# A change to a kernel

A Trainium2 kernel in raw Bass. Each change is traced through the code before it is run; then its result is given, and at the end why.

## The inputs

From the reference program:

~~~python
D_MODEL = 1024
BATCH = 1
SEQ = 256
DEPTH = 2
N_HEADS = 16
HEAD_DIM = D_MODEL // N_HEADS
ATTN_W = N_HEADS * HEAD_DIM
DIL_PAIRS = ((128, 1), (512, 4), (2048, 16))
N_DIL = len(DIL_PAIRS)
BLOCK = 128
KV_RANK = 256
N_IDX_HEADS = 8
IDX_DIM = 64
TOPK_MAX = 256
N_MEM = 256
N_CROSS_HEADS = 4
CROSS_HEAD_DIM = 64
CROSS_WIDTH = N_CROSS_HEADS * CROSS_HEAD_DIM
REL_BUCKETS = 32
REL_MAX_DIST = 2048
D_FF_DENSE = 2816
N_EXPERTS = 8
TOP_K_EXPERTS = 2
D_FF_EXPERT = 3584
RMS_EPS = 1e-6
NEG_INF = -1e30
A_IN = N_DIL * ATTN_W + 2 * ATTN_W + CROSS_WIDTH
B_IN = ATTN_W + KV_RANK + N_IDX_HEADS * IDX_DIM + IDX_DIM + N_IDX_HEADS + CROSS_WIDTH
OUT_IN = ATTN_W + CROSS_WIDTH
N_EVEN = (DEPTH + 1) // 2
N_ODD = DEPTH // 2
kernel_name = "hybrid_dilated_dsa_moe_decoder"
_drawn_inputs = setup_inputs
def setup_inputs(seed: int = 0) -> dict:
    key = jax.random.key(seed)
    ks = iter(jax.random.split(key, 32))
    nrm = lambda shape, fan_in: jax.random.normal(next(ks), shape, jnp.float32) * (fan_in ** -0.5)
    gain = lambda shape: 1.0 + 0.02 * jax.random.normal(next(ks), shape, jnp.float32)
    D = D_MODEL
    return {
        "x": jax.random.normal(next(ks), (BATCH, SEQ, D), jnp.float32),
        "mem": jax.random.normal(next(ks), (BATCH, N_MEM, D), jnp.float32),
        "rel_bias": 0.2 * jax.random.normal(next(ks), (REL_BUCKETS, N_HEADS), jnp.float32),
        "mem_norm": gain((D,)),
        "final_norm": gain((D,)),
        "mixer_norm": gain((DEPTH, D)),
        "ffn_norm": gain((DEPTH, D)),
        "w_mem_kv": nrm((DEPTH, D, 2 * CROSS_WIDTH), D),
        "w_out": nrm((DEPTH, OUT_IN, D), OUT_IN),
        "even_w_in": nrm((N_EVEN, D, A_IN), D),
        "even_w_gate": nrm((N_EVEN, D, D_FF_DENSE), D),
        "even_w_up": nrm((N_EVEN, D, D_FF_DENSE), D),
        "even_w_down": nrm((N_EVEN, D_FF_DENSE, D), D_FF_DENSE),
        "odd_w_in": nrm((N_ODD, D, B_IN), D),
        "odd_kv_norm": gain((N_ODD, KV_RANK)),
        "odd_w_uk": nrm((N_ODD, KV_RANK, N_HEADS, HEAD_DIM), KV_RANK),
        "odd_w_uv": nrm((N_ODD, KV_RANK, N_HEADS, HEAD_DIM), KV_RANK),
        "odd_w_router": nrm((N_ODD, D, N_EXPERTS), D),
        "odd_w_gate": nrm((N_ODD, N_EXPERTS, D, D_FF_EXPERT), D),
        "odd_w_up": nrm((N_ODD, N_EXPERTS, D, D_FF_EXPERT), D),
        "odd_w_down": nrm((N_ODD, N_EXPERTS, D_FF_EXPERT, D), D_FF_EXPERT),
    }
def setup_inputs(seed=0):
    import zlib
    import numpy as np
    out = dict(_drawn_inputs(seed))
    spreads = {}
    factors = {'mem_norm': 4.842, 'final_norm': 2.879, 'odd_kv_norm': 3.261}
    for name, (base, spread) in spreads.items():
        noise = np.random.default_rng([zlib.crc32(name.encode()), seed]).standard_normal(out[name].shape)
        drawn = base * np.exp(spread * noise) if base else spread * noise
        out[name] = __import__('jax').numpy.asarray(drawn.astype(out[name].dtype))
    for name, factor in factors.items():
        out[name] = (out[name] * factor).astype(out[name].dtype)
    return out
~~~

## The kernel

This version passes the check below. Parts that the changes do not touch are left out, as marked.

~~~python
import math
from contextlib import ExitStack
import numpy as np
import concourse.bass as bass
from concourse import mybir
F32 = mybir.dt.float32
F32R = mybir.dt.float32r
I32 = mybir.dt.int32
U32 = mybir.dt.uint32
ALU = mybir.AluOpType
ACT = mybir.ActivationFunctionType
P = 128
D = 1024
DC = D // P
SEQ = 256
TT = SEQ // P
# ... lines 17 to 53 left out
G_MEM, G_MIX0, G_FFN0, G_MIX1, G_FFN1, G_KV, G_N = 0, 8, 16, 24, 32, 40, 42
# ... lines 55 to 106 left out
class Units:
    def __init__(self):
        self.slot, self.previous, self.loads, self.at = [], [], [], {}
        last, loaded = [None] * SLOTS, [0] * SLOTS
# ... lines 111 to 133 left out
        add(("router", 0), SLOTS - 1)
        self.count = len(self.slot)
U = Units()
# ... lines 137 to 139 left out
def along(i, first, values):
    if isinstance(i, int):
# ... lines 142 to 170 left out
    last = PAIRS // 2 - 3
# ... lines 172 to 180 left out
def build(nc, x, mem, rel_bias, gains, final_norm, consts, w_mem_kv, w_out, even_w_in, even_w_gate,
# ... lines 182 to 206 left out
    with ExitStack() as ctx:
        def sb(name, shape, dt=F32):
            return ctx.enter_context(nc.sbuf_tensor(name, shape, dt))
        def sem(name):
            return ctx.enter_context(nc.semaphore(name))
        ps = ctx.enter_context(nc.psum_tensor("ps", [P, 8, 512], F32))
# ... lines 213 to 219 left out
        X = sb("X", [P, TT, D])
        XH = sb("XH", [P, TT, D])
# ... lines 222 to 226 left out
        gn = sb("gn", [P, G_N])
# ... lines 228 to 259 left out
        ss, ms, sd, rstd = (small[:, i:i + 2] for i in (0, 2, 4, 6))
# ... lines 261 to 276 left out
        g_hi = m_hi[:, 0:4, :].rearrange("p c n -> p (c n)").rearrange("p (c n) -> p c n", c=DC)
        g_lo = m_lo[:, 0:4, :].rearrange("p c n -> p (c n)").rearrange("p (c n) -> p c n", c=DC)
# ... lines 279 to 282 left out
        picked = XH[:, 0, :]
# ... lines 284 to 288 left out
        xT = XH[:, :, :].rearrange("p t d -> p (t d)").rearrange("p (c n) -> p c n", c=DC)
# ... lines 290 to 305 left out
        s_con, s_rel, s_idn, s_gns, s_one = map(sem, ("consts_in", "rel_in", "ident_in", "gains_in", "one_ready"))
        s_x, s_mem = ([sem(f"{n}{t}_in") for t in range(TT)] for n in ("x", "mem"))
        s_e, s_eb, s_scrw, s_bias, s_bm = map(sem, ("rel_rows", "rel_rows_sb", "rows_out", "bias_in", "bias_masked"))
        s_ss, s_ms, s_sd, s_rstd, s_xh, s_ntr, s_nhi, s_nlo = map(
            sem, ("sum_squares", "mean_square", "root", "rstd", "normalised", "norm_turned", "norm_hi", "norm_lo"))
        s_nma = sem("mean_square_part")
        s_gs, s_us, s_gc, s_uc = map(sem, ("gate_summed", "up_summed", "gate_half_copied", "up_half_copied"))
        s_xrow, s_diag, s_rb, s_rbe, s_gr = map(
            sem, ("routed_rows", "rstd_diagonal", "rstd_spread", "rstd_spread_sb", "gate_scaled"))
        s_xr, s_row0 = map(sem, ("residual_added", "row_quarter_complete"))
        s_raw = [sem(f"raw_in{s}") for s in range(SLOTS)]
        s_hi, s_lo, s_used = map(sem, ("unit_hi", "unit_lo", "unit_used"))
        names = ("evacuated", "turned_v", "values", "scores", "scores_read", "masked", "max", "exp",
                 "added", "summed", "third_left", "third_read", "probs", "probs_turned", "probsT", "mixed", "mix_hi", "mix_lo", "dve_rden")
        s_at = [{n: sem(f"{n}{l}") for n in names} for l in range(2)]
        s_me = sem("mem_evacuated")
        s_plo = sem("unit_lo_by_pool")
        s_fs, s_fh, s_fhi, s_fa = map(sem, ("ffn_silu", "ffn_hidden", "ffn_hidden_hi", "ffn_hidden_lo"))
        s_wi, s_qie, s_wie = map(sem, ("idx_weights_turned", "idx_qk_sb", "idx_weights_sb"))
        s_cch, s_ctr, s_chi, s_clo, s_isc, s_rl, s_acc, s_sel, s_tk = map(
            sem, ("latent_chain", "latent_turned", "latent_hi", "latent_lo", "idx_scores", "idx_relu", "idx_added",
                  "keys_chosen", "topk_chain"))
# ... lines 328 to 333 stand in the diff
            sem, ("pick_ready", "gathered", "tokens_hi", "tokens_lo", "put_turned", "putT"))
        s_added, s_turn = map(sem, ("sums_settled", "pool_turn"))
        s_im, s_idx, s_saved, s_rows, s_put, s_xback, s_now = map(
            sem, ("index_summed", "index_ready", "rows_saved", "rows_fetched", "rows_added", "x_back", "row_now_set"))
        s_silu, s_h, s_ht, s_ehi, s_elo, s_y, s_cmb, s_xadd = map(
            sem, ("silu_done", "hidden", "hidden_turned", "hidden_hi", "hidden_lo", "y_out", "combined", "x_added"))
        s_fin, s_out, s_fgin = map(sem, ("final", "stored", "final_gain_in"))
        s_yt, s_qss, s_fma, s_fms, s_fsd, s_frs, s_fg = map(
            sem, ("last_y_half", "quarter_squares", "final_mean_part", "final_mean", "final_root", "final_rstd",
                  "gained"))
        NORM_MEM, NORM_MIX0, NORM_FFN0, NORM_MIX1, NORM_FFN1, NORM_END = range(6)
        GCOL = (G_MEM, G_MIX0, G_FFN0, G_MIX1, G_FFN1)
        QT = 2 * TT
        PLAIN = (NORM_FFN0, NORM_FFN1)
        XH_AT = {NORM_MEM: 0, NORM_MIX0: QT, NORM_MIX1: 2 * QT}
        XR = {NORM_MIX0: 0, NORM_FFN0: QT, NORM_MIX1: 2 * QT, NORM_FFN1: 3 * QT}
        def views(pair, hh):
            n0 = SEQ if pair.cross else P
            w = n0 + SEQ
            o = 512 * hh if pair.nbr == 1 else 0
# ... lines 354 to 367 left out
        def value_bank(pair):
            return ps[:, 5 if pair.l == 0 else 2, 0:SEQ]
        def one_bank(pair):
            return pair.kind == "even" or pair.gs[-1] >= LATE
        def turned(pair, hh):
            return ps[:, 5 if hh == 0 or one_bank(pair) else 7, :]
        def probs(pair, hh):
            if pair.kind == "even":
                return (pn[:, 0:CAUSAL], pr[:, 0:CAUSAL])[hh]
            return pr[:, 512 * hh:512 * hh + (512 if pair.cross else CAUSAL)]
        def probs_turned(pair, hh):
            second = selm[:, :] if pair.kind == "even" else zq[:, 0:512]
            return (pts[:, :], second)[hh]
        def norm_bank(c):
            return ps[:, (0, 1, 5, 6)[c % 4], 0:SEQ]
        def mem_bank(l, values):
            return ps[:, ((3, 4), (2, 7))[l][values], :]
        def out_banks(t):
            return (ps[:, 2:4, :], ps[:, 4:8:3, :])[t]
# ... lines 387 to 392 stand in the diff
            return RC * P if pair.kind == "odd" and m > 0 else UNIT
        def ring_slot(i):
            return (i + 3) % RING
        def outs(split_unit, now, place):
            if isinstance(now.g, int):
                keys = late_units(now.l) + [("ffn", n) for n in range(4 if now.l == 0 else 0)]
                first = sum(n for (l, g, k), n in LATE_AT.items() if l == now.l and (g, k) < (now.g, place))
                for key in keys[first:first + LATE_AT.get((now.l, now.g, place), 0)]:
                    split_unit(0, 0, [U.at[key]])
        block = ctx.enter_context(nc.Block())
        @block.sync
        def _(sp):
            def load(i, first, units, src, n=UNIT):
                prev = [U.previous[u] for u in units]
                if prev[0] is not None:
                    sp.wait_ge(s_lo, along(i, first, [p + 1 for p in prev]))
                slot = U.slot[units[0]]
                dst = raw[slot][:, 0:n].rearrange("p (c n) -> p c n", c=src.shape[1])
                sp.dma_start(dst, src).then_inc(s_raw[slot], 16)
# ... lines 412 to 437 left out
            for t in range(TT):
                sp.dma_start(XH[:, t, :], mem_d[:, t, :]).then_inc(s_mem[t], 16)
# ... lines 440 to 442 left out
            for t in range(TT):
                sp.dma_start(X[:, t, :], x_d[:, t, :]).then_inc(s_x[t], 16)
# ... lines 445 to 483 left out
            load(0, 0, [U.at[("router", 0)]], w_router, NARROW)
# ... lines 485 to 508 left out
            sp.dma_start(X[:, :, :], sum_rows[0:SEQ, :].rearrange("(t p) d -> p t d", p=P)).then_inc(s_xback, 16)
            for t in range(TT):
                sp.wait_ge(s_fin, 2 * t + 2)
                sp.dma_start(out_d[:, t, :], XH[:, t, :]).then_inc(s_out, 16)
            sp.wait_ge(s_out, 16 * TT)
        @block.gpsimd
        def _(pool):
            pool.dma_start(gn[:, :], gains).then_inc(s_gns, 16)
# ... lines 517 to 536 left out
                    nc.gpsimd.tensor_tensor(bmp[:, par, :, b, :], bias[:, bass.ds(2 * g, 2), :],
                                            m.broadcast_to([P, 2, 256]), ALU.add).then_inc(s_bm, 1)
            mask_pair(0, 0, True)
            u = U.at[("pair", 0, 1, NBR + 1)]
            mask_pair(1, 1, True)
            pool.wait_ge(s_raw[U.slot[u]], 16 * U.loads[u])
            skew(4, HEADS)
            pool.wait_ge(s_bias, 16 * 2 * (P // COPIES))
            with pool.Fori(1, PAIRS // 2) as i:
                for par in range(2):
                    mask_pair(2 * i + par, par, False)
            for g in range(2):
                for m in range(3):
                    u = U.at[("pair", 1, g, m)]
                    slot, n = U.slot[u], width(pair_at(1, g), m)
                    pool.wait_ge(s_hi, u + 1)
                    nc.gpsimd.tensor_tensor(w_lo[:, slot, 0:n], raw[slot][:, 0:n], w_hi[:, slot, 0:n].bitcast(F32),
                                            ALU.subtract).then_inc(s_plo, 1)
            def save(rows, tile, count):
                pool.dma_start(rows[0:SEQ, :].rearrange("(t p) d -> p t d", p=P), tile[:, :, :]).then_inc(s_saved, 16)
# ... lines 557 to 566 stand in the diff
            pool.sem_inc(s_added, 1)
            pool.wait_ge(s_tab, 1)
            n_pass = pool.value_load(itab[0:1, 0:1], min_val=EXPERTS, max_val=NPASS)
            with pool.Fori(0, n_pass) as p:
                pool.wait_ge(s_y, p + 1)
                pool.wait_ge(s_now, p + 1)
                pool.sem_inc(s_turn, 1)
                pool.indirect_dma_start(sum_rows, bass.IndirectOffsetOnAxis(ap=row_now[:, 0:1], axis=0), ysb, None,
                                        compute_op=ALU.add).then_inc(s_put, 16)
                pool.wait_ge(s_put, 16 * p + 16)
                pool.sem_inc(s_added, 1)
                pool.wait_ge(s_idx, p + 2)
                pool.sem_inc(s_turn, 1)
                pool.indirect_dma_start(picked, None, token_rows,
                                        bass.IndirectOffsetOnAxis(ap=row_next[:, 0:1], axis=0)).then_inc(s_rows, 16)
            pool.wait_ge(s_fgin, 16)
            pool.wait_ge(s_xadd, 3)
            nc.gpsimd.tensor_tensor(XH[:, 1, 0:512], X[:, 1, 0:512], fin_gain[:, 0:512], ALU.mult).then_inc(s_fg, 1)
        @block.tensor
        def _(pe):
            mm, tr = nc.tensor.matmul, nc.tensor.transpose
            def mm3(dst, a, b, start, stop, **kw):
                mm(dst, a[0], b[0], start=start, stop=False, **kw)
                mm(dst, a[0], b[1], start=False, stop=False, **kw)
                return mm(dst, a[1], b[0], start=False, stop=stop, **kw)
# ... lines 592 to 601 left out
            def keep_warm(n, bank):
                two = h_two[:, 0, :, :].rearrange("p s n -> p (s n)")
                for _ in range(n):
                    mm(ps[:, bank, :], h_hi[:, 0, 0:P], two, start=True, stop=True)
            def norm_turn(k, chunks=range(4)):
                for c in chunks:
# ... lines 608 to 614 left out
                    for t in range(TT):
                        last = tr(norm_bank(c)[:, tok(t)], (X if k in PLAIN else XH)[:, t, c * P:(c + 1) * P], ident)
                    last.then_inc(s_ntr, 1)
            def product(dst, w, src, kc, norm=None):
# ... lines 619 to 624 left out
                last.then_inc(s_used, 1)
            def project(pair, m, norm=None):
                S = s_at[pair.l]
                n = pair.before() + m
                if not (isinstance(n, int) and n < 2):
# ... lines 630 to 645 left out
            def scores(pair):
# ... lines 647 to 654 left out
                for i in range(len(turns[0])):
                    for hh in range(2):
# ... lines 657 to 660 left out
                        last = mm(score_columns(pair, hh, t, b, b + 1)[:, 0, :], qT[r, pair.par, b, tok(t)],
# ... lines 662 to 675 left out
            def mix(pair):
# ... lines 677 to 682 left out
                for t in range(TT):
                    for hh in range(2):
                        h = slice(HD * hh, HD * hh + HD)
                        n0 = 0 if pair.cross else P * t
                        last = mm(ps[h, 6, n0:SEQ], v[:, t, h], probs_turned(pair, hh)[:, SEQ * t:SEQ * (t + 1) - n0],
# ... lines 688 to 690 left out
            def out_unit(l, ch):
# ... lines 692 to 707 left out
                last.then_inc(s_used, 1)
            def step(now, nxt, aft):
# ... lines 710 to 714 left out
                if isinstance(now.g, int) and now.g >= LATE:
# ... lines 716 to 753 left out
            for _ in range(10):
                mm(ps[:, 3, 0:SEQ], zq[:, 0:P], zq[:, 0:SEQ], start=True, stop=True)
# ... lines 756 to 758 left out
            mm(ps[0:HEADS, 2, 0:384], relb[:, :], con[0:BUCKETS, C_HOT:C_HOT + 384], start=True, stop=True).then_inc(s_e, 1)
            for n in range(8):
# ... lines 761 to 777 left out
                last.then_inc(s_used, 1)
# ... lines 779 to 783 left out
            def ffn_unit(i, first, ns, start=False, stop=False, norm=None):
# ... lines 785 to 788 left out
                if kind == "down":
# ... lines 790 to 796 left out
                    last.then_inc(s_used, 1)
# ... lines 798 to 801 left out
                for k in range(DC):
                    if norm is not None:
                        pe.wait_ge(s_nlo, DC * norm + k + 1)
                    mm(ps[:, bank, :], w[0][:, k, :], h_two[:, k, :, :].rearrange("p s n -> p (s n)"),
                       start=k == 0, stop=k == DC - 1, skip_group_check=True)
                    last = mm(ps[:, bank, 0:SEQ], w[1][:, k, :], h_hi[:, k, :], start=False, stop=k == DC - 1,
# ... lines 808 to 810 left out
                last.then_inc(s_used, 1)
# ... lines 812 to 814 left out
            mm(ps[:, 0, 0:SEQ], ones, diag, start=True, stop=True).then_inc(s_rb, 1)
# ... lines 816 to 827 left out
            def narrow(u, sb_count):
                product(ps[0:8, 7, 0:SEQ], split(0, 0, [u], DC, NARROW), HS, DC, NORM_FFN1 if sb_count == 2 else None)
# ... lines 830 to 839 left out
            def latent(n):
# ... lines 841 to 845 left out
                last.then_inc(s_used, 1)
            for h in range(IDX_HEADS):
# ... lines 848 to 853 left out
                mm(ps[:, h % 2, 0:P], qiT[r, h // 2, 0:P], kiT[r, 0:P], start=True, stop=True)
                mm(ps[:, h % 2, P:CAUSAL], qiT[r, h // 2, P:SEQ], kiT[r, :], start=True, stop=True).then_inc(s_isc, 1)
# ... lines 856 to 860 left out
                for c in range(RC):
                    for t in range(TT):
                        last = tr(ps[:, 2, c * SEQ + t * P:c * SEQ + (t + 1) * P], cN[:, t, c * P:(c + 1) * P], ident)
                last.then_inc(s_ctr, 1)
                keep_warm(8, 4)
            pe.wait_ge(s_rl, IDX_HEADS)
            pe.wait_ge(s_wie, 1)
            stream(1, behind_queries=turn_latent)
            for n, (bank, chunks) in enumerate(ROW_GROUPS):
                if n in (0, 2):
                    pe.wait_ge(s_xr, XR[NORM_FFN1] - 1 + n // 2)
                for k, c in enumerate(chunks):
                    for t in range(TT):
                        last = tr(ps[:, bank, k * SEQ + t * P:k * SEQ + (t + 1) * P], X[:, t, c * P:(c + 1) * P], ident)
                last.then_inc(s_rowt, 1)
            pe.wait_ge(s_lo, BASE)
            for n, (bank, chunks) in enumerate(ROW_GROUPS):
                pe.wait_ge((s_xta, s_xtd)[n in (1, 4)], n // 4 + 1 if n in (1, 4) else (1, None, 2, 3)[n])
                for c in chunks:
                    for t in range(TT):
# ... lines 881 to 887 stand in the diff
            mm(ps[:, 6, 8:16], ones, sel[:, 0, :], start=True, stop=False)
            mm(ps[:, 6, 8:16], tri, sel[:, 1, :], start=False, stop=True).then_inc(s_rank, 1)
            mm(ps[:, 7, 0:8], ones, sel[:, 0, :], start=True, stop=False)
            mm(ps[:, 7, 0:8], ones, sel[:, 1, :], start=False, stop=True).then_inc(s_rank, 1)
            def gather_first():
# ... lines 893 to 902 stand in the diff
                    last = tr(ps[:, gather_bank(c), (c % 4) * P:(c % 4 + 1) * P], picked[:, c * P:(c + 1) * P], ident)
                    if c % 4 == 3:
                        last.then_inc(s_gat, 1)
            def index(p):
                pe.wait_ge(s_S, p + 1)
                for t in range(TT):
                    last = mm(ps[:, 6, 0:2], Sg[:, t, :], known[:, t, :], start=(t == 0), stop=(t == TT - 1))
                last.then_inc(s_im, 1)
            def combine_last():
                pe.wait_ge(s_S, n_pass + 2)
                for t in range(TT):
                    last = tr(ps[:, 2, tok(t)], Sg[:, t, :], ident)
                last.then_inc(s_sgt, 1)
                pe.wait_ge(s_sgte, 1)
                for t in range(TT):
                    for hf in range(2):
                        if t == 0:
                            pe.wait_ge((s_y, s_yt)[hf], (n_pass + 1, 1)[hf])
                        mm(ps[:, (6, 0)[t] + hf, :], SGT[:, tok(t)], ysb[:, hf * 512:(hf + 1) * 512],
                           start=True, stop=True).then_inc(s_cmb, 1)
            def expert_unit(u, p):
# ... lines 924 to 936 left out
                else:
# ... lines 938 to 940 left out
                    for k in range(2):
                        w = tuple(a[:, slot, k * 512:(k + 1) * 512] for a in (w_hi, w_lo))
                        if FTS[j] == WIDE:
                            last = mm3(ps[:, b0 + k, :], part((g_hi, g_lo), A_, q, A_), w, q == 0, q == last_q)
                        else:
                            last = mm3(ps[:, b0, :], part((g_hi, g_lo), A_, 2 * q + k, A_), w,
                                       q == 0 and k == 0, q == last_q and k == 1)
                last.then_inc(s_used, 1)
# ... lines 949 to 958 left out
            with pe.Fori(0, n_pass) as p:
                for u in range(PASS_UNITS):
                    if u in (0, DC // 2):
                        pe.wait_ge(s_glo, 2 * p + 1 + 2 * u // DC)
# ... lines 963 to 976 left out
        def _(act):
            A = nc.scalar.activation
            def hi(i, first, units, n=UNIT):
# ... lines 980 to 982 left out
                if prev[0] is not None:
                    act.wait_ge(s_used, along(i, first, [p + 1 for p in prev]))
# ... lines 985 to 988 left out
            def norm_stats(k):
                src = XH if k == NORM_MEM else X
                if k == NORM_MEM:
                    act.wait_ge(s_one, 1)
                    A(small[:, 56:57], small[:, 57:58], ACT.Sqrt)
                elif k == NORM_MIX0:
                    act.wait_ge(s_rstd, 1)
                if k > NORM_MIX0:
                    act.wait_ge(s_con, 16)
                    A(small[:, 56:57], con[:, C_ONES:C_ONES + 1], ACT.Sqrt)
                if k == NORM_END:
                    act.wait_ge(s_xadd, TT)
                for t in range(TT):
                    if t == 1 and k in PLAIN:
                        norm_hi(k)
                    if k <= NORM_MIX0:
                        act.wait_ge((s_mem, s_x)[k][t], 16)
                        A((z, pr)[t][:, 0:D], src[:, t, :], ACT.Square, accum_out=ss[:, t:t + 1]).then_inc(s_ss, 1)
                    else:
                        for hf in range(2):
                            act.wait_ge(s_xr, XR[k] - QT + 2 * t + hf + 1)
                            if k == NORM_FFN1 and (t, hf) == (1, 1):
                                narrow_out(U.at[("router", 0)], 2)
                            q = slice(hf * 512, (hf + 1) * 512)
                            A((z, pr)[t][:, q], src[:, t, q], ACT.Square, accum_out=qss[:, t, hf:hf + 1]).then_inc(s_ss, 1)
                act.wait_ge(s_ms, k + 1)
                A(sd, ms, ACT.Sqrt).then_inc(s_sd, 1)
            def norm_hi(k, behind=None):
                act.wait_ge(s_gns, 16)
                dst = m_hi if k == NORM_MEM else h_hi
                for c in range(DC):
                    act.wait_ge(s_ntr, DC * k + c + 1)
                    A(dst[:, c, :], norm_bank(c), ACT.Copy,
                      scale=gn[:, GCOL[k] + c:GCOL[k] + c + 1]).then_inc(s_nhi, 1)
                    if behind is not None:
                        behind(c)
            def evac(pair, m):
# ... lines 1026 to 1028 left out
                act.wait_ge(s_used, along(pair.idx, pair.span[0], [u + 1 for u in pair.unit(m)]))
                if pair.gs[0] == NPAIR - 1:
                    act.wait_ge(S["scores"], 2 * (pair.g - 2) + 2)
                elif not (isinstance(pair.g, int) and pair.g < 2):
                    act.wait_ge(S["mixed"], 2 * pair.g - 1)
                if not pair.cross and m == pair.nbr + 1 and not (isinstance(pair.g, int) and pair.g < 1):
# ... lines 1035 to 1037 left out
            def exps(pair, hh):
# ... lines 1039 to 1043 left out
                for t, (a, b) in enumerate(((0, n0), (n0, n0 + SEQ))):
                    last = A(pv[:, :, a:b], zv[:, :, a:b], ACT.Exp, bias=nmx[:, hh, t:t + 1], accum_out=den[:, hh, t:t + 1])
# ... lines 1046 to 1117 left out
            def mem_out(l):
                act.wait_ge(s_used, U.at[("mem", 4 * l + 3)] + 1)
# ... lines 1120 to 1137 left out
            A(small[:, 56:57], con[:, C_ONES:C_ONES + 1], ACT.Silu)
            for n in range(4, SLOTS):
                hi(0, 0, [U.at[("ffn", n)]])
            def half_copy(i, first, ns):
# ... lines 1142 to 1145 left out
                act.wait_ge(s_used, along(i, first, [U.at[("ffn", n)] + 1 for n in ns]))
# ... lines 1147 to 1149 left out
            def silu(i, first, ns):
# ... lines 1151 to 1157 left out
                A(fsg[:, c0 % 2, :], fgr[:, c0 % 2, :], ACT.Silu).then_inc(s_fs, 1)
# ... lines 1159 to 1179 left out
            def narrow_out(u, count):
                act.wait_ge(s_used, u + 1)
                nc.scalar.copy(nar, ps[0:8, 7, 0:SEQ]).then_inc(s_nar, 1)
            act.wait_ge(s_used, U.at[("idx", IDX_KEY)] + 1)
            nc.scalar.copy(kiT[:, :], ps[:, 2, 0:SEQ])
            for j in range(2):
                act.wait_ge(s_used, U.at[("idx", IDX_Q + 2 * j + 1)] + 1)
# ... lines 1187 to 1193 left out
            for h in range(IDX_HEADS):
# ... lines 1195 to 1197 left out
                A(rl[:, h % 2, :], ps[:, h % 2, 0:CAUSAL], ACT.Relu, scale=HD ** -0.5).then_inc(s_rl, 1)
# ... lines 1199 to 1201 left out
            act.wait_ge(s_used, U.at[("idx", IDX_C + 1)] + 1)
            for t in range(TT):
                last = A((tmp, pts)[t][:, 0:RANK], ps[:, 5 + t, 0:RANK], ACT.Square, accum_out=ss[:, t:t + 1])
# ... lines 1205 to 1208 left out
            A(sd, ms, ACT.Sqrt).then_inc(s_cch, 1)
            act.wait_ge(s_wie, 2)
            for t in range(TT):
                last = A(cN[:, t, :], ps[:, 5 + t, 0:RANK], ACT.Copy, scale=rstd[:, t:t + 1])
            last.then_inc(s_cch, 1)
            act.wait_ge(s_ctr, 1)
            for c in range(RC):
                A(c_hi[:, c, :], ps[:, 2, c * SEQ:(c + 1) * SEQ], ACT.Copy, scale=gn[:, G_KV + c:G_KV + c + 1]).then_inc(s_chi, 1)
            stream(1, 3)
            def expert_hi(u, p):
# ... lines 1219 to 1221 left out
                act.wait_ge(s_used, PASS_UNITS * p + BASE + u - SLOTS + 1)
                nc.scalar.copy(w_hi[:, slot, :], ring[s][:, (u % 2) * UNIT:(u % 2 + 1) * UNIT]).then_inc(s_hi, 1)
            for u in range(3):
                expert_hi(u, 0)
            A(small[:, 56:57], con[:, C_ONES:C_ONES + 1], ACT.Sqrt)
            expert_hi(3, 0)
            def square(t, hf):
                act.wait_ge(s_xr, XR[NORM_FFN1] - QT + 2 * t + hf + 1)
                q = slice(hf * 512, (hf + 1) * 512)
                A((z, pr)[t][:, q], X[:, t, q], ACT.Square, accum_out=qss[:, t, hf:hf + 1]).then_inc(s_ss, 1)
            def row_group(n):
                bank, chunks = ROW_GROUPS[n]
                act.wait_ge(s_rowt, n + 1)
                nc.scalar.copy(xT[:, chunks[0]:chunks[-1] + 1, :],
                               ps[:, bank, 0:SEQ * len(chunks)].rearrange("p (c n) -> p c n", n=SEQ)).then_inc(s_xta, 1)
            square(0, 0)
            square(0, 1)
            for n in (0, 2, 3):
                row_group(n)
            square(1, 0)
            square(1, 1)
            act.wait_ge(s_ms, NORM_FFN1 + 1)
# ... lines 1244 to 1254 stand in the diff
                        last.then_inc(s_ghi, 1)
            def hidden_hi(j, p):
                act.wait_ge(s_ht, NT * p + j + 1)
                n = FTS[j]
                nc.scalar.copy(e_hi[:, j % 2, :, :].rearrange("p k n -> p (k n)")[:, 0:n],
                               hidden_banks(j)).then_inc(s_ehi, 1)
            def y_out(p, n=D):
                act.wait_ge(s_used, PASS_UNITS * p + BASE)
                act.wait_ge(s_now, p + 1)
                act.wait_ge(s_added, p + 1)
                A(ysb[:, 0:n], ps[:, 4:6, :].rearrange("p k n -> p (k n)")[:, 0:n], ACT.Copy,
                  scale=gate_now).then_inc(s_y, 1)
            def one_pass(p, last):
                for u in range(SLOTS, PASS_UNITS):
                    v = u - SLOTS
                    kind, j, q = ORDER[v]
                    if kind == "gate" and v == last_unit(kind, j):
                        act.wait_ge(s_used, PASS_UNITS * p + BASE + v + 1)
                        act.wait_ge(s_h, NT * p + j + 1)
                        A(esg[:, 0:FTS[j]], ps[:, 0:2, :].rearrange("p k n -> p (k n)")[:, 0:FTS[j]],
                          ACT.Silu).then_inc(s_silu, 1)
                    if v == LAST_TOKENS:
                        gathered(p + 1)
                    if v in TURN_AT:
                        hidden_hi(TURN_AT.index(v), p)
                    expert_hi(u, p)
                if not last:
                    for u in range(SLOTS):
# ... lines 1283 to 1289 stand in the diff
            n_pass = act.value_load(itab[0:1, 0:1], min_val=EXPERTS, max_val=NPASS)
            y_out(0)
            n_last = act.value_load(itab[0:1, 4:5], min_val=EXPERTS - 1, max_val=NPASS - 1)
            with act.Fori(0, n_last) as p:
                one_pass(p, False)
            one_pass(n_last, True)
            A(small[:, 56:57], con[:, C_ONES:C_ONES + 1], ACT.Sqrt)
            y_out(n_pass, D // 2)
            for t in range(TT):
                for hf in range(2):
                    act.wait_ge(s_xadd, 2 * t + hf + 1)
                    A((pr, esg)[t][:, hf * 512:(hf + 1) * 512], X[:, t, hf * 512:(hf + 1) * 512], ACT.Square,
                      accum_out=qss[:, t, hf:hf + 1]).then_inc(s_qss, 1)
                act.wait_ge(s_fms, t + 1)
                A(fsd[:, t:t + 1], fms[:, t:t + 1], ACT.Sqrt).then_inc(s_fsd, 1)
            act.wait_ge(s_frs, TT)
            act.wait_ge(s_fg, 1)
            A(XH[:, 1, 0:512], XH[:, 1, 0:512], ACT.Copy, scale=frs[:, 1:2]).then_inc(s_fin, 1)
        @block.vector
        def _(dve):
            V = nc.vector
            def rest(dst, src, lead):
                return V.tensor_tensor(dst, src, lead.bitcast(F32), ALU.subtract)
            def lo(i, first, units, n=UNIT):
# ... lines 1314 to 1322 left out
            def rest_scaled(dst, src, gain, lead):
                return V.scalar_tensor_tensor(out=dst, in0=src, scalar=gain, in1=lead.bitcast(F32),
                                              op0=ALU.mult, op1=ALU.subtract)
            def norm_root(k):
                dve.wait_ge(s_sd, k + 1)
                V.reciprocal(rstd, sd).then_inc(s_rstd, 1)
                dve.wait_ge(s_rstd, k + 1)
            def norm_rows(k):
                src = XH if k == NORM_MEM else X
                if k <= NORM_MIX0:
                    dve.wait_ge(s_ss, TT * (k + 1))
                    V.tensor_scalar(ms, ss, 1.0 / D, EPS, ALU.mult, ALU.add).then_inc(s_ms, 1)
                else:
                    n = TT * (NORM_MIX0 + 1) + QT * (k - NORM_FFN0)
                    dve.wait_ge(s_ss, n + 3)
                    V.tensor_scalar(fma, qss[:, :, 0], 1.0 / D, EPS, ALU.mult, ALU.add).then_inc(s_nma, 1)
                    dve.wait_ge(s_nma, k - NORM_MIX0)
                    dve.wait_ge(s_ss, n + 4)
                    V.scalar_tensor_tensor(out=ms, in0=qss[:, :, 1], scalar=1.0 / D, in1=fma, op0=ALU.mult,
# ... lines 1342 to 1347 left out
                for hf in range(2):
                    q = slice(hf * 512, (hf + 1) * 512)
                    for t in range(TT):
                        V.tensor_scalar(XH[:, t, q], src[:, t, q], rstd[:, t:t + 1], None, ALU.mult).then_inc(s_xh, 1)
            def norm_lo(k, behind=None):
                hi_, lo_ = (m_hi, m_lo) if k == NORM_MEM else (h_hi, h_lo)
                for c in range(DC):
                    dve.wait_ge(s_nhi, DC * k + c + 1)
                    rest_scaled(lo_[:, c, :], norm_bank(c), gn[:, GCOL[k] + c:GCOL[k] + c + 1],
# ... lines 1357 to 1359 left out
            def read_scores(pair, hh, t, b0, b1):
# ... lines 1361 to 1363 left out
                if pair.cross:
                    return V.tensor_scalar(dst, src, SCALE, None, ALU.mult)
                cols = slice(P, SEQ) if t == 0 else slice(0, SEQ)
                add = bmp[:, pair.par, hh, b0:b1, cols] if pair.l == 0 else bias[:, bass.ds(2 * pair.g + hh, 1), cols]
                return V.scalar_tensor_tensor(out=dst, in0=src, scalar=SCALE, in1=add, op0=ALU.mult, op1=ALU.add)
# ... lines 1369 to 1388 left out
            def head_probs(pair, hh):
# ... lines 1390 to 1406 left out
                for t, (a, b) in enumerate(((0, n0), (n0, n0 + SEQ))):
                    last = V.tensor_scalar(probs(pair, hh)[:, a:b], src[:, a:b], rden[:, hh, t:t + 1], None, ALU.mult)
# ... lines 1409 to 1456 left out
            def residual(n, need, banks):
                for t in range(TT):
                    for hf in range(2):
                        if (t, hf) != (1, 1):
                            dve.wait_ge(s_row0, 3 * (n - 1) + 2 * t + hf + 1)
                        else:
                            dve.wait_ge(s_used, need)
                        Xq = X[:, t, hf * 512:(hf + 1) * 512]
# ... lines 1465 to 1484 left out
            for t in range(TT):
                last = V.tensor_scalar(diag[:, t * P:(t + 1) * P], ident, rstd[:, t:t + 1], None, ALU.mult)
# ... lines 1487 to 1492 left out
            def hidden(i, first, ns):
# ... lines 1494 to 1498 left out
                dve.wait_ge(s_used, along(i, first, [U.at[("ffn", n)] + 1 for n in ns]))
                if kind == "gate":
# ... lines 1501 to 1505 left out
                    V.tensor_tensor(fgr[:, par, :], fgr[:, par, :], spread, ALU.mult).then_inc(s_gr, 1)
# ... lines 1507 to 1511 left out
                V.tensor_tensor(fh[:, par, :], fh[:, par, :], fsg[:, par, :], ALU.mult).then_inc(s_fh, 1)
                dve.wait_ge(s_fh, along(i, first, [2 * FFN[n][1] + 1 for n in ns]))
                V.tensor_tensor(fh[:, par, :], fh[:, par, :], spread, ALU.mult).then_inc(s_fh, 1)
# ... lines 1515 to 1541 left out
            V.tensor_scalar(wis, ps[:, 7, 256:272].rearrange("p (t k) -> p t k", t=TT), IDX_HEADS ** -0.5, None,
                            ALU.mult).then_inc(s_wie, 1)
            dve.wait_ge(s_wie, 1)
            tiles = ((0, P), (P, CAUSAL))
            for h in range(IDX_HEADS):
# ... lines 1547 to 1549 left out
                for t, (a, b) in enumerate(tiles):
                    w = wis[:, t, h:h + 1]
                    if h == 0:
                        last = V.tensor_scalar(scr[:, 0, a:b], rl[:, 0, a:b], w, None, ALU.mult)
                    else:
                        last = V.scalar_tensor_tensor(out=scr[:, 0, a:b], in0=rl[:, h % 2, a:b], scalar=w,
                                                      in1=scr[:, 0, a:b], op0=ALU.mult, op1=ALU.add)
# ... lines 1557 to 1561 left out
            def meanwhile(k):
                if k == 0:
                    split_by_pool(pair_at(1, 0), 0, 1, 2)
                if k == 4:
                    dve.wait_ge(s_cch, 1)
                    V.tensor_scalar(ms, ss, 1.0 / RANK, EPS, ALU.mult, ALU.add).then_inc(s_cch, 1)
                if k == 5:
                    split_by_pool(pair_at(1, 1), 0)
                    dve.wait_ge(s_cch, 3)
                    V.reciprocal(rstd, sd).then_inc(s_wie, 1)
                if k == 7:
                    dve.wait_ge(s_chi, RC)
                    for c in range(RC):
                        rest_scaled(c_lo[:, c, :], ps[:, 2, c * SEQ:(c + 1) * SEQ], gn[:, G_KV + c:G_KV + c + 1],
# ... lines 1576 to 1578 left out
            def choose_keys():
# ... lines 1580 to 1596 left out
                V.tensor_scalar(scr[:, 1 - cur, :], scr[:, cur, :], -1e35, NEG, ALU.is_gt, ALU.mult).then_inc(s_tk, 1)
# ... lines 1598 to 1602 left out
            u = U.at[("router", 0)]
            dve.wait_ge(s_raw[U.slot[u]], 16 * U.loads[u])
            V.tensor_tensor(w_rg, raw[U.slot[u]][:, 0:NARROW].rearrange("p (c e) -> p c e", c=DC),
                            gn[:, G_FFN1:G_FFN1 + DC].rearrange("p (c o) -> p c o", o=1).broadcast_to([P, DC, EXPERTS]),
                            ALU.mult).then_inc(s_lo, 1)
# ... lines 1608 to 1625 left out
            dve.wait_ge(s_used, U.at[("router", 0)] + 1)
# ... lines 1627 to 1642 left out
            norm_rows(NORM_FFN1)
            dve.wait_ge(s_sl, 1)
            V.tensor_scalar(absent, sel, 4.0 * SEQ, -4.0 * SEQ, ALU.mult, ALU.add)
            V.memset(slotc, -1.0)
            V.memset(gatec, 0.0)
            norm_root(NORM_FFN1)
            V.tensor_tensor(dlt, dlt, rstd, ALU.mult).then_inc(s_dlt, 1)
# ... lines 1650 to 1652 left out
            for t in range(TT):
                last = V.tensor_scalar(Sg_rstd[:, t, :], iota, slotc[:, t, 0:1], rstd[:, t:t + 1], ALU.is_equal, ALU.mult)
            last.then_inc(s_S0, 1)
            V.scalar_tensor_tensor(out=slot1, in0=rank, scalar=1.0, in1=sel, op0=ALU.add, op1=ALU.mult)
            def pick(p):
                for t in range(TT):
                    at = slotc[:, t, p:p + 1] if isinstance(p, int) else slotc[:, t, bass.ds(p, 1)]
                    last = V.tensor_scalar(Sg[:, t, :], iota, at, None, ALU.is_equal)
                return last
            def knowledge(p):
                one = slice(p, p + 1) if isinstance(p, int) else bass.ds(p, 1)
# ... lines 1664 to 1677 left out
            for k in range(EXTRA):
                V.scalar_tensor_tensor(out=ind[:, k, :], in0=pc, scalar=k + 1.0, in1=over,
                                       op0=ALU.is_equal, op1=ALU.mult)
# ... lines 1681 to 1688 left out
            for t in range(TT):
                V.tensor_scalar(gate_e[:, t, :], oh0[:, t, :], g1[:, t:t + 1], None, ALU.mult)
            link(V.tensor_tensor(g2, ex2, g1, ALU.mult))
            for t in range(TT):
                last = V.scalar_tensor_tensor(out=gatec[:, t, 0:EXPERTS], in0=oh1[:, t, :], scalar=g2[:, t:t + 1],
                                              in1=gate_e[:, t, :], op0=ALU.mult, op1=ALU.add)
            link(last)
            knowledge(0)
            pick(0).then_inc(s_S, 1)
            junks = [0]
            def summed(a, add, b, into):
                junk = tmp[:, junks[0]:junks[0] + 8]
                junks[0] += 8
                return V.scalar_tensor_tensor(out=junk, in0=a, scalar=1.0 if add is None else add, in1=b,
                                              op0=ALU.mult if add is None else ALU.add, op1=ALU.mult, accum_out=into)
            def tables():
                for k in range(EXTRA):
                    summed(iota8, None, ind[:, k, :], tabf[:, 1 + k:2 + k])
                    for t in range(TT):
                        col = slice(EXPERTS + k, EXPERTS + k + 1)
                        summed(slot1[:, t, :], 4.0 * SEQ, ind[:, k, :], slotc[:, t, col])
                        last = summed(gatec[:, t, 0:EXPERTS], None, ind[:, k, :], gatec[:, t, col])
                link(last)
                link(V.tensor_scalar(slotc[:, :, EXPERTS:NPASS], slotc[:, :, EXPERTS:NPASS], 4.0 * SEQ + 1 + CAP, None,
                                     ALU.subtract))
                V.tensor_copy(itab[:, 1:4], tabf[:, 1:4]).then_inc(s_tab, 1)
            dve.sem_inc(s_h, 1)
# ... lines 1716 to 1725 stand in the diff
                        last.then_inc(s_glo, 1)
            def hidden_lo(j, p):
                dve.wait_ge(s_ehi, NT * p + j + 1)
                lo_, hi_ = (a[:, j % 2, :, :].rearrange("p k n -> p (k n)")[:, 0:FTS[j]] for a in (e_lo, e_hi))
                rest(lo_, hidden_banks(j), hi_).then_inc(s_elo, 1)
            def one_pass(p, last):
                for u in range(SLOTS, PASS_UNITS):
                    v = u - SLOTS
                    kind, j, q = ORDER[v]
                    if kind == "up" and v == last_unit(kind, j):
                        dve.wait_ge(s_silu, NT * p + j + 2)
                        dve.wait_ge(s_used, PASS_UNITS * p + BASE + v + 1)
                        V.tensor_tensor(eh[:, 0:FTS[j]], esg[:, 0:FTS[j]],
                                        ps[:, 2:4, :].rearrange("p k n -> p (k n)")[:, 0:FTS[j]], ALU.mult).then_inc(s_h, 1)
                        if j == 1:
                            dve.wait_ge(s_im, p + 1)
                            knowledge(p + 1)
                            pick(p + 1).then_inc(s_S, 1)
                    if v == INDEX_AT:
                        dve.wait_ge(s_added, p + 2)
                        V.tensor_copy(row_now[:, :], row_next[:, :])
                        V.tensor_copy(gate_now, gate_next).then_inc(s_now, 1)
                        dve.wait_ge(s_now, p + 2)
                        index_out(p + 1)
                    if v == LAST_TOKENS:
                        gathered(p + 1)
                    if v in TURN_AT:
                        hidden_lo(TURN_AT.index(v), p)
                    expert_lo(u, p)
# ... lines 1755 to 1761 stand in the diff
            dve.wait_ge(s_tab, 1)
            n_pass = dve.value_load(itab[0:1, 0:1], min_val=EXPERTS, max_val=NPASS)
            n_last = dve.value_load(itab[0:1, 4:5], min_val=EXPERTS - 1, max_val=NPASS - 1)
            with dve.Fori(0, n_last) as p:
                one_pass(p, False)
            one_pass(n_last, True)
            pick(n_pass - 1).then_inc(s_S, 1)
            dve.wait_ge(s_sgt, 1)
            V.tensor_copy(SGT, ps[:, 2, 0:256]).then_inc(s_sgte, 1)
            dve.wait_ge(s_used, PASS_UNITS * n_pass + BASE)
            dve.wait_ge(s_added, n_pass + 1)
            V.tensor_scalar(ysb[:, 512:D], ps[:, 5, :], gate_now, None, ALU.mult).then_inc(s_yt, 1)
            def add_rows(t, hf):
                dve.wait_ge(s_cmb, 2 * t + hf + 1)
                q = slice(hf * 512, (hf + 1) * 512)
                V.tensor_tensor(X[:, t, q], X[:, t, q], ps[:, (6, 0)[t] + hf, :], ALU.add).then_inc(s_xadd, 1)
            def mean_part(t):
                dve.wait_ge(s_qss, 2 * t + 1)
                V.tensor_scalar(fma[:, t:t + 1], qss[:, t, 0:1], 1.0 / D, EPS, ALU.mult, ALU.add).then_inc(s_fma, 1)
            def mean_rest(t):
                dve.wait_ge(s_qss, 2 * t + 2)
                dve.wait_ge(s_fma, t + 1)
                V.scalar_tensor_tensor(out=fms[:, t:t + 1], in0=qss[:, t, 1:2], scalar=1.0 / D, in1=fma[:, t:t + 1],
                                       op0=ALU.mult, op1=ALU.add).then_inc(s_fms, 1)
# ... lines 1786 to 1788 left out
            def final_rows(t, hf):
                dve.wait_ge(s_frs, t + 1)
                q = slice(hf * 512, (hf + 1) * 512)
                V.scalar_tensor_tensor(out=XH[:, t, q], in0=X[:, t, q], scalar=frs[:, t:t + 1], in1=fin_gain[:, q],
                                       op0=ALU.mult, op1=ALU.mult).then_inc(s_fin, 1)
# ... lines 1794 to 1829 left out
~~~

## The check

Each version is built for the chip and then run in the instruction-level simulator with its race detector on. The run must end, and the outputs must be finite and agree with the reference within bounds. A version can fail by a data race, a semaphore race, a deadlock, NaN or inf, wrong values, a read of memory that it has not written, or a refusal by the build. The simulator fills memory that was never written with NaN and refuses most reads of bytes that still belong to an earlier tile.

## Change 1, to the kernel above

~~~diff
--- before.py
+++ after.py
@@ -328,6 +328,7 @@
         s_nar, s_ex2, s_rch, s_sl, s_rank, s_tab = map(
             sem, ("narrow_sb", "gate_exp", "route_chain", "chosen", "ranked", "passes_known"))
         s_ring = [sem(f"ring_in{s}") for s in range(RING)]
+        s_gat0, s_ghi0 = map(sem, ("first_gathered", "first_tokens_hi"))
         s_rowt, s_xta, s_xtd, s_dlt, s_S0 = map(
             sem, ("rows_turned", "rowsT_by_act", "rowsT_by_dve", "logit_gap", "first_pick"))
         s_S, s_gat, s_ghi, s_glo, s_sgt, s_sgte = map(
@@ -387,6 +388,8 @@
         ROW_GROUPS = ((0, (0, 1)), (1, (2, 3)), (5, (4, 5)), (6, (6,)), (2, (7,)))
         def gather_bank(c):
             return (1, 3)[c // 4]
+        def first_bank(c):
+            return ps[:, (1, 3, 4, 5)[c // 2], (c % 2) * P:(c % 2 + 1) * P]
         def hidden_banks(j):
             return ps[:, 6:8, :].rearrange("p k n -> p (k n)")[:, 0:FTS[j]]
         def width(pair, m):
@@ -557,10 +560,6 @@
                 pool.dma_start(rows[SEQ:SEQ + CAP, :], tile[:, 0, :]).then_inc(s_saved, 16)
             pool.wait_ge(s_xr, QT * 3)
             save(sum_rows, X, 0)
-            pool.wait_ge(s_used, U.at[("router", 0)] + 1)
-            pool.wait_ge(s_rstd, NORM_FFN1 + 1)
-            for t in range(TT):
-                nc.gpsimd.tensor_scalar(XH[:, t, :], X[:, t, :], rstd[:, t:t + 1], None, ALU.mult).then_inc(s_xrow, 1)
             pool.wait_ge(s_xrow, TT)
             save(token_rows, XH, 2)
             pool.wait_ge(s_saved, 4 * 16)
@@ -881,7 +880,7 @@
                         last = mm(ps[:, 3, t * 8:(t + 1) * 8], xT[:, c, tok(t)], w_rg[:, c, :], start=c == 0 and t == 0,
                                   stop=c == DC - 1, skip_group_check=True)
             last.then_inc(s_used, 1)
-            for _ in range(4):
+            for _ in range(6):
                 mm(ps[:, 4, :], m_hi[:, 0, 0:P], m_hi[:, 0:2, :].rearrange("p c n -> p (c n)"), start=True, stop=True)
             pe.wait_ge(s_sl, 1)
             mm(ps[:, 6, 0:8], tri, sel[:, 0, :], start=True, stop=True)
@@ -893,10 +892,10 @@
                 pe.wait_ge(s_S0, 1)
                 for c in range(DC):
                     for t in range(TT):
-                        last = mm(ps[:, gather_bank(c), (c % 4) * P:(c % 4 + 1) * P], X[:, t, c * P:(c + 1) * P],
+                        last = mm(first_bank(c), X[:, t, c * P:(c + 1) * P],
                                   Sg_rstd[:, t, :], start=(t == 0), stop=(t == TT - 1))
-                    if c % 4 == 3:
-                        last.then_inc(s_gat, 1)
+                    if c % 2:
+                        last.then_inc(s_gat0, 1)
             def gather(p):
                 pe.wait_ge(s_rows, 16 * p)
                 for c in range(DC):
@@ -1244,11 +1243,14 @@
             A(sd, ms, ACT.Sqrt).then_inc(s_sd, 1)
             act.wait_ge(s_dlt, 1)
             A(ex2, dlt, ACT.Exp).then_inc(s_ex2, 1)
+            act.wait_ge(s_used, U.at[("router", 0)] + 1)
+            for t in range(TT):
+                A(XH[:, t, :], X[:, t, :], ACT.Copy, scale=rstd[:, t:t + 1]).then_inc(s_xrow, 1)
             act.sem_inc(s_silu, 1)
             def gathered(p):
                 for c in range(DC):
                     if c % 4 == 0:
-                        act.wait_ge(s_gat, 2 * p + c // 4 + 1)
+                        act.wait_ge(s_gat, 2 * p + c // 4 - 1)
                     last = A(g_hi[:, c, :], ps[:, gather_bank(c), (c % 4) * P:(c % 4 + 1) * P], ACT.Copy,
                              scale=gn[:, G_FFN1 + c:G_FFN1 + c + 1])
                     if c % 4 == 3:
@@ -1283,7 +1285,12 @@
                         if u == SLOTS - 1:
                             y_out(p + 1)
                         expert_hi(u, p + 1)
-            gathered(0)
+            for c in range(DC):
+                if c % 2 == 0:
+                    act.wait_ge(s_gat0, c // 2 + 1)
+                last = A(g_hi[:, c, :], first_bank(c), ACT.Copy, scale=gn[:, G_FFN1 + c:G_FFN1 + c + 1])
+                if c % 2:
+                    last.then_inc(s_ghi0, 1)
             for u in range(4, SLOTS):
                 expert_hi(u, 0)
             act.wait_ge(s_tab, 1)
@@ -1716,10 +1723,8 @@
             dve.sem_inc(s_elo, 1)
             def gathered(p):
                 for c in range(DC):
-                    if c == DC // 2 and isinstance(p, int) and p == 0:
-                        tables()
                     if c % 4 == 0:
-                        dve.wait_ge(s_ghi, 2 * p + c // 4 + 1)
+                        dve.wait_ge(s_ghi, 2 * p + c // 4 - 1)
                     last = rest_scaled(g_lo[:, c, :], ps[:, gather_bank(c), (c % 4) * P:(c % 4 + 1) * P],
                                        gn[:, G_FFN1 + c:G_FFN1 + c + 1], g_hi[:, c, :])
                     if c % 4 == 3:
@@ -1755,7 +1760,13 @@
                 if not last:
                     for u in range(SLOTS):
                         expert_lo(u, p + 1)
-            gathered(0)
+            for c in range(DC):
+                if c % 2 == 0:
+                    dve.wait_ge(s_ghi0, c // 2 + 1)
+                last = rest_scaled(g_lo[:, c, :], first_bank(c), gn[:, G_FFN1 + c:G_FFN1 + c + 1], g_hi[:, c, :])
+                if c % 4 == 3:
+                    last.then_inc(s_glo, 1)
+            tables()
             for u in range(4, SLOTS):
                 expert_lo(u, 0)
             index_out(0)
~~~

### Trace

1. The diff, hunk by hunk.
- Semaphores `s_gat0` and `s_ghi0` are added.
- `first_bank(c)` puts chunk c in bank (1, 3, 4, 5)[c // 2], columns (c % 2)·128 onward.
- Pool loses its waits on `s_used` and `s_rstd` and the two `XH` scalings that increment `s_xrow`.
- PE warm-up matmuls into bank 4 go from 4 to 6.
- `gather_first` writes `first_bank(c)` and increments `s_gat0` on odd c.
- ACT gains a router wait and two `XH` writes with `s_xrow`. Its `gathered(p)` threshold drops by 2.
- ACT's `gathered(0)` becomes an inline loop on `s_gat0`/`s_ghi0`.
- DVE's `gathered` loses `tables()` and its threshold drops by 2. An inline first gather replaces `gathered(0)`, then `tables()` follows.

2. New semaphores and bounds. The highest column is 255 of 512, so each chunk pair stays in one bank. Each destination is [128, 128], the shape used before. Both names are created once, before use.

3. Removed pool block: which waits went with it? `s_used >= router + 1` protected `xT`, an alias of `XH`, until the router product had read it. ACT now has the same wait. PE had waited on `s_xta` and `s_xtd` for every row group before that product, so the copies into `xT` by ACT and DVE are ordered too.
The other wait was `s_rstd >= NORM_FFN1 + 1`. ACT has `act.wait_ge(s_dlt, 1)`. DVE increments `s_dlt` on `V.tensor_tensor(dlt, dlt, rstd, ALU.mult)`, after `norm_root` has itself waited on `s_rstd`. The reciprocal therefore precedes the ACT reads.
`X` is complete because ACT's four `square` calls wait on `s_xr`.

4. Is the new ACT instruction legal? Copy is filler in every table set according to the Trainium skill's page "ScalarE: Activation LUTs", so the preceding Exp does not matter. `s_xrow` receives two increments and pool waits for TT = 2 before `save(token_rows, XH, 2)`. The first indirect load into `picked` (`XH[:, 0, :]`) follows pool's wait for `s_saved` at 64, so the saved rows are read before they are overwritten.

5. Could the later reload of `X` race with ACT's new reads? The SP lines before that DMA are partly left out. Pool's first `s_added` increment follows `s_xrow`, and each pass's scatter follows that, so the sums are not final before those reads finish.

6. Warm-up: all six matmuls write the same bank 4 as the old four and read `m_hi`, which `g_hi` aliases. ACT writes `g_hi` only after `s_gat0 >= 1`, from a later PE matmul. PE matmuls complete in program order, so the reads are done.

7. Are the four banks free when `gather_first` writes?
- Bank 1: row group 1, copied by DVE, and PE waited on `s_xtd >= 1`.
- Bank 3: router logits, in use for the first gather before as well. DVE reaches `s_S0` after selection, rank and `dlt`.
- Bank 4: last written by PE itself.
- Bank 5: row group 2 is read by ACT's `row_group(2)`, the second `s_xta` increment. PE waited on `s_xta >= 2` for n = 2.
The rank results are in banks 6 and 7 and are untouched.

8. Accumulation: for c = 0, t = 0 starts and t = 1 stops, then c = 1 starts in the same bank. The start clears bits and not data, and chunk 0's group is already finished. c = 6, 7 in bank 5 behave alike.

9. Collisions during the first gather. PE increments at c = 1, 3, 5, 7, giving 1 to 4. ACT at c = 0 waits for 1, at c = 2 for 2, at c = 6 for 4. By then PE has left that bank. DVE waits for `s_ghi0` at 1, 2, 3, 4, and each increment follows ACT's second read of the bank. ACT and DVE never meet in a bank, and `g_hi` is complete before DVE reads it.

10. Does pass 0 overwrite live gather data? `s_glo` reaches 1 after c = 3 and 2 after c = 7. PE unit 0 waits for 1, which frees banks 1 and 3; unit 4 waits for 2, which frees 4 and 5. Gate sums use 0:2, up sums 2:4 and y 4:6. Units 0 to 3 need only the banks freed by the first increment, unless one wrote banks 4 or 5. The unit order is left out, but a down product needs hidden values from a completed gate over eight chunks, so it cannot come first.

11. `y_out(0)` reads banks 4 and 5, now gather banks. Can it meet DVE's reads there? ACT first executes `act.wait_ge(s_tab, 1)`. `tables()` now follows the whole DVE loop, so the `s_tab` increment follows the last bank 5 read. Its position after the loop closes this hazard. The data is initialised: warm-up filled all of bank 4, and row group 2's two chunks of 256 filled bank 5. The values are finite, as before; how the dummy row is discarded is unchanged.

12. Does moving `tables()` deadlock? It now needs `s_ghi0 = 4`, hence all of `gather_first` and ACT's loop. ACT waits on `s_tab` only after that loop. Previously `tables()` already needed the first half of `gather_first`, and that function issues all eight chunks without an inner wait, so a PE wait for `s_tab` cannot sit between them. ACT's `XH` writes wait on nothing later than the router product and `s_dlt`. Pool gives `s_added = 1` before it needs `s_tab`.

13. Shifted counts. The first real `gathered(1)` waits for 2·1 + 0 − 1 = 1, then 2; PE's `gather(1)` gives increments 1 and 2, since `gather_first` no longer touches `s_gat`. `gathered(2)` waits for 3 and 4. The last, p = n_pass, waits for 2·n_pass − 1 and 2·n_pass. `s_ghi` matches. `s_glo` keeps two increments per gather, so PE's `2 * p + 1 + 2 * u // DC` still holds. Subtraction on a loop expression already occurs in `BASE + u - SLOTS + 1`.

14. `tables()` data: `ind`, `slot1` and `gatec` were written earlier on DVE. The `g_lo` writes that now stand between are independent, and the later results are linked before `itab`.

15. Weighing: no fault was found on the printed lines. The riskiest new access is `y_out(0)` on banks 4 and 5 beside DVE's first gather, closed by `act.wait_ge(s_tab, 1)` with `tables()` after the loop. Next is `XH` written by ACT, closed by the router wait and `s_dlt`. The forecast is a pass.

Verdict before the run: it passes the check (chance of passing: 89 in 100).

### Result

The version failed with a data race.

~~~text
PsumBankConflict: PSUM bank conflict (core 0): Activation READ(ps) and the earlier DVE READ(ps) both use PSUM bank 4, partitions 0-31, and nothing orders them: the earlier instruction is DVE instruction #870 and engine Activation is only synchronized with DVE instructions through #853.
Prior Instruction I-9357 : DVE TensorScalarPtr out=[dt.float32r@m_lo_set+640:[[2560, 128], [1, 128]]] in=[dt.float32@ps_set+2176:[[4096, 128], [1, 128]], dt.float32@gn_set+37:[[42, 128], [1, 1]], dt.float32@m_hi_set+640:[[2560, 128], [1, 128]]] op0=AluOpType.mult reverse0=False op1=AluOpType.subtract reverse1=False apply_transpose=False is_tensor_scalar_addr=False is_scalar_tensor_tensor=True is_tensor_tensor_scan=False negate_second_output=False 
Current Instruction I-6896 : ACT Activation wait:S[sums_settled]>=1 out=[dt.float32@z_set:[[1152, 128], [1, 1024]]] in=[dt.float32@ps_set+2048:[[4096, 128], [1, 1024]], 0, dt.float32@selm_set+265:[[384, 128], [1, 1]], 0] func=ActivationFunctionType.Copy  update:S[y_out]++1
~~~

## Trying a fix

ACT #I-6896 is `y_out(0)`, reading banks 4 and 5 after `s_added >= 1`. DVE #870 (I-9357) is the first gather's `rest_scaled` at c = 5: `ps` offset 2176 is bank 4, column 128. ACT passed `s_tab >= 1`, yet knows DVE only through #853, so `tables()` after the loop cannot have supplied that count. It copies only `itab[:, 1:4]`; `itab` columns 0 and 4 come from left-out lines, which likely make the first `s_tab` increment before `pick(0)`. Step 11 misread that wait. Putting chunks 4 to 7 in `first_bank` banks 4 and 5 set the fault off. `y_out(0)` must wait for DVE's c = 7 read. `s_glo >= 2` counts exactly that and covers both banks; `s_tab >= 2` would rest on unseen lines.

~~~diff
--- before.py
+++ after.py
@@ -1296,4 +1296,5 @@
             act.wait_ge(s_tab, 1)
             n_pass = act.value_load(itab[0:1, 0:1], min_val=EXPERTS, max_val=NPASS)
+            act.wait_ge(s_glo, 2)
             y_out(0)
             n_last = act.value_load(itab[0:1, 4:5], min_val=EXPERTS - 1, max_val=NPASS - 1)
~~~

The second `s_glo` increment is on c = 7, after every DVE read of banks 4 and 5, so both are free for `y_out(0)`. The DVE loop needs only `s_ghi0`, which ACT gives before this wait, so no cycle appears. The third increment needs `s_ghi` from ACT's `gathered(1)`, after the wait, so the count is not raced. What remains is a second fault hidden in the moved `tables()` or in left-out waits. Chance of passing: 87 in 100.

The patched version passed the check.

The run confirms that `s_glo >= 2` removes the conflict with no new fault in the simulator; the patched version was not run on a chip. The patch cures the fault and gives up the unsafe overlap of `y_out(0)` with DVE's first gather. Where the first `s_tab` increment stands remains a guess at left-out lines. "every DVE read of banks 4 and 5" holds for the first gather alone: DVE later reads `ps[:, 5, :]` too.

## Why change 1 failed

The deciding rule is in the message and the Trainium skill's PSUM page: ACT and DVE may not touch one bank and quadrant together, reads included. Before the change, the first gather used only banks 1 and 3, which `y_out(0)` never reads. That page reports a collision error and wrong read data on trn2, so a run on a chip could end with both when the reads overlap (not run).

The trace in hindsight. Step 11 found the right pair, then closed it wrongly with "the `s_tab` increment follows the last bank 5 read". It assumed that the increment in `tables()` is the one that meets a wait for 1. The printed code argued against this: ACT loads `itab[0:1, 0:1]` and `itab[0:1, 4:5]`, and the copy in `tables()` writes neither column. Another writer had to exist, so it had to be asked whether an earlier increment brings `s_tab` to 1. Without that closure, no printed increment that ACT waited for ordered the last reads of the first gather before `y_out(0)`.

Step 9's "ACT and DVE never meet in a bank" holds for the two first-gather loops only. Step 12's finding of no deadlock still stands, though it treats ACT's `s_tab` wait as one that needs `tables()`. Step 15 named the riskiest access correctly and repeated the false closure.

To carry over. When a change moves PSUM data into banks another engine reads and one semaphore wait is to order them, find which increment meets that threshold; if the bytes loaded behind the wait are not those the assumed producer writes, look for an earlier increment. Two reads of one PSUM bank and quadrant by ACT and DVE need ordering too.
